# A change to a kernel

A Trainium2 kernel in raw Bass. Each change is traced through the code before it is run; then its result is given, and at the end why.

## The inputs

From the reference program:

~~~python
D_MODEL = 1024
BATCH = 1
SEQ = 512
DEPTH = 1
CHUNK = 64
EPS = 1e-6
FFN_DIM = 2816
GLA_HEADS = 4
GLA_DK = D_MODEL // 2
GLA_DV = D_MODEL
GLA_HK = GLA_DK // GLA_HEADS
GLA_HV = GLA_DV // GLA_HEADS
GLA_GK_RANK = 16
GLA_GATE_NORM = 16.0
SSM_D_INNER = 2 * D_MODEL
SSM_HEADDIM = 64
SSM_HEADS = SSM_D_INNER // SSM_HEADDIM
SSM_GROUPS = 8
SSM_HPG = SSM_HEADS // SSM_GROUPS
SSM_DSTATE = 128
SSM_CONV = 4
SSM_CONV_DIM = SSM_D_INNER + 2 * SSM_GROUPS * SSM_DSTATE
ATT_HEADS = 16
ATT_HD = D_MODEL // ATT_HEADS
ATT_W = ATT_HEADS * ATT_HD
ATT_LEFT_CHUNKS = 8
ATT_MAX_REL = 256
N_BRANCH = 3
IN_SIZES = (GLA_DK, GLA_DK, GLA_DV, GLA_DV, GLA_GK_RANK, SSM_D_INNER, SSM_CONV_DIM, SSM_HEADS, ATT_W, ATT_W, ATT_W, N_BRANCH * D_MODEL)
N_IN = sum(IN_SIZES)
kernel_name = 'hybrid_gla_ssd_chunkattn_macaron'
F32 = jnp.float32
~~~

The reference program's inputs, by name, type and shape:

~~~text
x: float32 [1, 512, 1024]
ffn1_norm: float32 [1, 1024]
ffn1_w_gate: float32 [1, 1024, 2816]
ffn1_w_up: float32 [1, 1024, 2816]
ffn1_w_down: float32 [1, 2816, 1024]
mix_norm: float32 [1, 1024]
w_in: float32 [1, 1024, 15408]
gla_w_gk: float32 [1, 16, 512]
gla_b_gk: float32 [1, 512]
gla_norm: float32 [1, 256]
ssm_conv_w: float32 [1, 4, 4096]
ssm_conv_b: float32 [1, 4096]
ssm_dt_bias: float32 [1, 32]
ssm_A_log: float32 [1, 32]
ssm_D: float32 [1, 32]
ssm_norm: float32 [1, 2048]
attn_rel_bias: float32 [1, 513, 16]
gate_bias: float32 [1, 3072]
w_branch_gla: float32 [1, 1024, 1024]
w_branch_ssm: float32 [1, 2048, 1024]
w_branch_attn: float32 [1, 1024, 1024]
w_out: float32 [1, 1024, 1024]
ffn2_norm: float32 [1, 1024]
ffn2_w_gate: float32 [1, 1024, 2816]
ffn2_w_up: float32 [1, 1024, 2816]
ffn2_w_down: float32 [1, 2816, 1024]
final_norm: float32 [1024]
~~~

## The kernel

This version passes the check below. Parts that the changes do not touch are left out, as marked.

~~~python
from contextlib import ExitStack
import numpy as np
import concourse.bass as bass
from concourse import mybir
F32 = mybir.dt.float32
F32R = mybir.dt.float32r
ALU = mybir.AluOpType
ACT = mybir.ActivationFunctionType
P = 128
T = 512
D = 1024
KT = D // P
FFN = 2816
FT = FFN // P
TT = T // P
CH = 64
NCH = T // CH
# ... lines 18 to 75 left out
ROUND = {
    "scalar": {
        "conv_begun": 4, "conv_tanh": 4, "x_copied": 1, "b_copied": 1, "decay_exp": 1, "z_tanh": 2,
        "ssm_squares": 4, "ssm_scaled_act": 2, "ssm_hi": 2,
# ... lines 80 to 82 left out
    "vector": {
        "conv_const": 1, "group_const": 1, "group_norm": 1, "seg_ready": 1, "xdt_ready": 1, "xte_ready": 1, "cb_masked": 1,
        "m_ready": 1, "conv_done": 4, "ssm_chain": 13, "ssm_y": 4, "ssm_scaled": 2, "ssm_lo": 2,
# ... lines 86 to 90 left out
    "tensor": {
        "xb_turned": 1, "cb_done": 1, "u_done": 2, "intra_done": 1, "inter_done": 1,
        "ssm_turned": 1,
# ... lines 94 to 98 left out
def after(name, r, j=0):
    return PER[name] * (r + 1) + j + 1
def last(name, r):
    return PER[name] * (r + 1) + PER[name] if not isinstance(r, int) or r >= 0 else PER[name]
def build(nc, a, out):
    ctx = ExitStack()
    with ctx:
# ... lines 106 to 170 left out
        NH = sb("NH", [P, KT, T], F32R)
        NL = sb("NL", [P, KT, T], F32R)
# ... lines 173 to 175 left out
        XT = sb("XT", [P, 2, T], F32, w)
        BT = sb("BT", [P, T], F32, w)
        CT = sb("CT", [P, T], F32, w)
# ... lines 179 to 197 left out
        SS = sb("SS", [P, NCH, 256], F32, w)
        ST = sb("ST", [P, 256], F32, w)
        Y = sb("Y", [P, TT, 256], F32, w)
# ... lines 201 to 213 left out
        GS = sb("GS", [P, NCH, 256], F32, w)
        GO = sb("GO", [P, TT, 256], F32, w)
        EL = sb("EL", [P, NCH], F32, w)
# ... lines 217 to 247 left out
        G = ctx.enter_context(nc.psum_tensor("G", [P, 3, T], F32))
        I01 = ctx.enter_context(nc.psum_tensor("I01", [P, 2 * T], F32))
        I2 = ctx.enter_context(nc.psum_tensor("I2", [P, T], F32))
        I34 = ctx.enter_context(nc.psum_tensor("I34", [P, 2 * T], F32))
        kept_rows = nc.dram_tensor("kept_rows", (2, TT * HS, CH), F32, kind="Internal").ap()
        sems = {}
# ... lines 254 to 257 left out
        split_hi, split_lo, slab_done = sem("split_hi"), sem("split_lo"), sem("slab_done")
# ... lines 259 to 340 left out
        def _(pool):
# ... lines 342 to 366 left out
                pool.wait_ge(norm_var, 4 + half_no)
                cols = slice(2 * half_no, 2 * half_no + 2)
                nc.gpsimd.tensor_tensor(rstd4[:, cols], var4[:, cols], minus_half[:, cols], ALU.pow).then_inc(norm_rstd, 1)
            def norm(k):
                pool.wait_ge(norm_var, k + 1)
                nc.gpsimd.tensor_tensor(rstd4[:, 0:TT], var4[:, 0:TT], minus_half[:, 0:TT], ALU.pow).then_inc(norm_rstd, 1)
            def ssm(g):
                pool.wait_ge(sems["ssm_squares"], last("ssm_squares", g))
                pool.wait_ge(sems["ssm_scaled"], last("ssm_scaled", g - 1))
                pool.wait_ge(sems["ssm_scaled_act"], last("ssm_scaled_act", g - 1))
                inc(nc.gpsimd.tensor_tensor(var4[:, 0:TT], ss4[:], four_eps[:], ALU.add), "ssm_var")
                pool.wait_ge(sems["ssm_var"], after("ssm_var", g))
                inc(nc.gpsimd.tensor_tensor(rstd4[:, 0:TT], var4[:, 0:TT], minus_half[:, 0:TT], ALU.pow), "ssm_rstd")
            def gla(hd):
                pool.wait_ge(sems["gla_var"], after("gla_var", hd))
                inc(nc.gpsimd.tensor_tensor(rstd4[:, 0:TT], var4[:, 0:TT], minus_half[:, 0:TT], ALU.pow), "gla_rstd")
            def ffn(f):
                def tile(ft, t):
                    pool.wait_ge(gate_ready, FT * f + ft + 1)
                    nc.gpsimd.tensor_tensor(hid[:, t, :], hid[:, t, :], rms[:], ALU.mult).then_inc(gate_rms, 1)
                tile(0, 0)
                with pool.Fori(0, FT // 3) as i:
                    for t in range(3):
                        tile(3 * i + t + 1, (t + 1) % 3)
            norm(0)
            pool.wait_ge(wgk_landed, 3 * 16)
            nc.gpsimd.tensor_copy(WGK[:], wgk_raw).then_inc(wgk_split, 1)
            pool.wait_ge(wgk_split, 1)
            nc.gpsimd.tensor_tensor(WGK[32:64, :], wgk_raw[32:64, :], WGK[32:64, :].bitcast(F32),
                                    ALU.subtract).then_inc(wgk_split, 1)
            pool.wait_ge(wgk_split, 2)
            ffn(0)
            norm(1)
            with pool.Fori(0, NG - 1) as i:
                ssm(i)
            ssm(NG - 1)
            pool.wait_ge(sems["ssm_lo"], last("ssm_lo", NG - 1))
            nc.gpsimd.memset(RM[:], 1.0).then_inc(gk_pool, 1)
            pool.wait_ge(gk_pool, 1)
            nc.gpsimd.memset(RM[:].rearrange("p (c t) -> p c t", t=CH)[:, :, 0:1], 0.0).then_inc(gk_pool, 1)
            for hd in range(HG - 1):
                gla(hd)
            k_last = At(W_GLA + 6 * (HG - 1) + 3)
            pool.wait_ge(g_free[k_last.slot], k_last.read)
            for s in range(2):
                nc.gpsimd.memset(bias[0:CH, s, T - CH:T], MASKED).then_inc(bias_masked, 1)
            gla(HG - 1)
            norm(2)
            ffn(1)
            norm_last(0)
            norm_last(1)
        @block.tensor
        def _(pe):
            mm = nc.tensor.matmul
            pe.wait_ge(consts, 1)
            for _ in range(WARM):
                mm(I2[:, 0:P], ones[:], ones[:], start=True, stop=True)
            for name, k in ROUND["tensor"].items():
# ... lines 425 to 441 stand in the diff
                if piece == (4 if fresh else 0):
                    need_slab(n)
                which, k0 = piece // 2, piece % 2 * 4
                W, R = ((WH, RH), (WH, RL), (WL, RH))[which]
                for k in range(k0, k0 + 4):
                    ins = mm(dst, slab(W, n)[:, k * P:(k + 1) * P], R[:, k, :], start=piece == 0 and k == 0,
                             stop=piece == 5 and k == KT - 1)
                if piece == 5:
                    ins.then_inc(slab_done, 1)
            def fm_fresh(dst, n, stage, source=(UH, UL, uh_ready, ul_ready), before=None):
                RH, RL, hi_ready, lo_ready = source
                need_slab(n)
                for k in range(KT):
                    if before is not None and k == KT - 2:
                        before()
                    pe.wait_ge(hi_ready, 8 * stage + k + 1)
                    mm(dst, slab(WH, n)[:, k * P:(k + 1) * P], RH[:, k, :], start=k == 0, stop=False)
                    mm(dst, slab(WL, n)[:, k * P:(k + 1) * P], RH[:, k, :], start=False, stop=False)
                    pe.wait_ge(lo_ready, 8 * stage + k + 1)
                    ins = mm(dst, slab(WH, n)[:, k * P:(k + 1) * P], RL[:, k, :], start=False, stop=k == KT - 1)
                ins.then_inc(slab_done, 1)
            def fm_first(dst, n):
                pe.wait_ge(split_hi, n.value + 1)
                for k in range(AHEAD):
                    pe.wait_ge(uh_ready, k + 1)
                    mm(dst, slab(WH, n)[:, k * P:(k + 1) * P], UH[:, k, :], start=k == 0, stop=False)
                for k in range(AHEAD):
                    pe.wait_ge(ul_ready, k + 1)
                    mm(dst, slab(WH, n)[:, k * P:(k + 1) * P], UL[:, k, :], start=False, stop=False)
                need_slab(n)
                for k in range(AHEAD):
                    mm(dst, slab(WL, n)[:, k * P:(k + 1) * P], UH[:, k, :], start=False, stop=False)
                for k in range(AHEAD, KT):
                    pe.wait_ge(uh_ready, k + 1)
                    mm(dst, slab(WH, n)[:, k * P:(k + 1) * P], UH[:, k, :], start=False, stop=False)
                    mm(dst, slab(WL, n)[:, k * P:(k + 1) * P], UH[:, k, :], start=False, stop=False)
                    pe.wait_ge(ul_ready, k + 1)
                    ins = mm(dst, slab(WH, n)[:, k * P:(k + 1) * P], UL[:, k, :], start=False, stop=k == KT - 1)
                ins.then_inc(slab_done, 1)
            def tm_tile(n, wn, j, thirds=range(3), source=(NH, NL)):
                if j == 0 and thirds[0] == 0:
                    need_slab(n)
                    need_slab(n + 1)
                dst = G[:, (wn + j // 2).slot, (j % 2) * 256:(j % 2 + 1) * 256]
                for which in thirds:
                    U, W = ((source[0], WH), (source[1], WH), (source[0], WL))[which]
                    for k in range(KT):
                        ins = mm(dst, U[:, k, j * P:(j + 1) * P],
                                 slab(W, n + k // 4)[:, (k % 4) * 256:(k % 4 + 1) * 256],
                                 start=which == 0 and k == 0, stop=which == 2 and k == KT - 1)
                if j == TT - 1 and which == 2:
                    ins.then_inc(slab_done, 2)
            def bank_free(wn):
                pe.wait_ge(g_free[wn.slot], wn.free)
            def bank_read(wn):
                pe.wait_ge(g_free[wn.slot], wn.read)
            def norm_total(k):
                pe.wait_ge(acc_updated, RES0 + 8 * k + 8)
# ... lines 500 to 526 left out
            def last_half(half_no, steps):
                n0 = N_DOWN2 + 3 * (KT - 1)
                dst = (I01[:, T:T + 256], I34[:, 0:256])[half_no]
                for c, which in steps:
                    n, (k0, k1) = At(n0 + c), DOWN_K[c]
                    need_slab(n)
                    W, R = ((WH, HH), (WH, HL), (WL, HH))[which]
                    for k in range(k0, k1):
                        ins = mm(dst, slab(W, n)[:, (k - k0) * P:(k - k0 + 1) * P], R[:, k, HALVES[half_no]],
                                 start=(c, which) == (0, 0) and k == 0, stop=(c, which) == (2, 2) and k == k1 - 1)
# ... lines 537 to 543 left out
            def ffn(f):
                n0, nd = (N_FFN1, N_DOWN1) if f == 0 else (N_FFN2, N_DOWN2)
                def tile(ft, n):
                    pe.wait_ge(hid_ready, FT * f + ft + 1)
                    fm(G[:, n.slot, :], n, UH, UL)
                    pe.wait_ge(gate_scaled, FT * f + ft + 1)
                    fm(G[:, (n + 1).slot, :], n + 1, UH, UL)
# ... lines 551 to 557 left out
                if f == 0:
# ... lines 559 to 565 left out
                    fm(I01[:, 0:T], n + 3, UH, UL)
                    fm(I01[:, T:], n + 4, UH, UL)
                    fm(I34[:, T:], n + 5, UH, UL)
# ... lines 569 to 581 left out
                def down(m, t, c, n):
# ... lines 583 to 586 left out
                    blocks(I01[:, t * T:(t + 1) * T], n, *DOWN_K[c], HH, HL, c == 0, c == 2).then_inc(slab_done, 1)
# ... lines 588 to 591 left out
                if f:
                    for c in range(3):
                        down(KT - 2, 0, c, At(nd + 3 * (KT - 2) + c))
                    pe.wait_ge(h_updated, 8 * 2 + KT)
                    steps = [(c, which) for c in range(3) for which in range(3)]
                    last_half(0, steps).then_inc(last_done, 1)
                    last_half(1, steps[:2])
                    first_sums()
                    last_half(1, steps[2:4])
                    spread_half(0)
                    last_half(1, steps[4:]).then_inc(last_done, 1)
            def half(c):
                return slice(CH * (c % 2), CH * (c % 2) + CH)
            def dt_turn():
                bank_read(At(0))
                for j in range(TT):
                    ins = nc.tensor.transpose(I01[:, j * 32:(j + 1) * 32], dtv[LR_ROWS:P, j * P:(j + 1) * P],
                                              ident[LR_ROWS:P, LR_ROWS:P])
                ins.then_inc(dt_pe, 1)
            def dt_sums():
                pe.wait_ge(dt_dve, DA_READY)
                da = SC[:, 0:4, :].rearrange("p j h -> p (j h)")
                mm(I34[:, 0:128], upto_t[:], da, start=True, stop=True)
                mm(I34[:, 128:256], after_r[:].bitcast(F32), da, start=True, stop=True)
                for c in range(NCH):
                    o = (T if c % 2 else 256) + 32 * (c // 2)
                    ins = mm(I34[:, o:o + 32], ones[half(c), :], SC[half(c), c // 2, :], start=True, stop=True)
                ins.then_inc(dt_pe, 1)
            def ssm_turn(g):
                pe.wait_ge(sems["conv_done"], last("conv_done", g))
                pe.wait_ge(sems["ssm_lo"], last("ssm_lo", g - 1))
                pe.wait_ge(sems["cb_masked"], last("cb_masked", g - 1))
                for j in range(TT):
                    for f in range(2):
                        nc.tensor.transpose(I01[:, j * 256 + f * P:j * 256 + (f + 1) * P],
                                            XT[:, f, j * P:(j + 1) * P], ident[:])
                for j in range(TT):
                    ins = nc.tensor.transpose(I2[:, j * P:(j + 1) * P], BT[:, j * P:(j + 1) * P], ident[:])
                inc(ins, "xb_turned")
            def rows_turn():
                pe.wait_ge(dt_act, 7)
                nc.tensor.transpose(I34[:, 0:P], SC[:, 24:28, :].rearrange("p j h -> p (j h)"),
                                    ident[:]).then_inc(rows_turned, 1)
            def ssm_cb_u(g):
                pe.wait_ge(sems["b_copied"], after("b_copied", g))
                for c in range(NCH):
                    ins = mm(I2[half(c), (c // 2) * CH:(c // 2 + 1) * CH], BT[:, c * CH:(c + 1) * CH],
                             CT[:, c * CH:(c + 1) * CH], start=True, stop=True)
                inc(ins, "cb_done")
                pe.wait_ge(sems["xte_ready"], after("xte_ready", g))
                pe.wait_ge(sems["xdt_ready"], after("xdt_ready", g))
                pe.wait_ge(sems["x_copied"], after("x_copied", g))
                for c in range(4):
                    ins = mm(update(c), BK[half(c), c // 2, :], XTE[half(c), c // 2, :],
                             start=True, stop=True)
                inc(ins, "u_done")
                pe.wait_ge(rows_copied, 1)
                pe.wait_ge(sems["ssm_y"], after("ssm_y", g - 1, 0))
                for c in range(4, 7):
# ... lines 651 to 656 stand in the diff
                        for s in (half(0), half(1)):
                            ins = mm(I01[s, j * 256 + rr * CH:j * 256 + (rr + 1) * CH], M[s, j, rr, :],
                                     XDT[s, j, rr * CH:(rr + 1) * CH], start=True, stop=True)
                inc(ins, "intra_done")
# ... lines 661 to 668 stand in the diff
            def turn_back(src, dst, ready, g, done):
                for name in ready:
                    pe.wait_ge(sems[name], last(name, g))
                for f in range(2):
                    for j in range(TT):
# ... lines 674 to 685 stand in the diff
                        bank_free(wn + t)
                        bank_free(wn + t + 1)
                        for j in range(TT):
                            tm_tile(n + t, wn + t, j)
                            between.get(u + j, lambda: None)()
                        t, u = t + 2, u + 4
            def output(n, wn, RH, RL):
                bank_free(wn)
                fm(G[:, wn.slot, :], n, RH, RL)
            def output_half(n, wn, half_no):
                if half_no == 0:
                    bank_free(wn)
                need_slab(n)
                blocks(G[:, wn.slot, :], n, half_no * KT, half_no * KT + KT, SH, SL, half_no == 0,
                       half_no == 1).then_inc(slab_done, 1)
            def output_part(n, wn, k0, k1, RH, RL, begin, end, block0=0):
                for which, (W, R) in enumerate(((WH, RH), (WH, RL), (WL, RH))):
                    for k in range(k0, k1):
                        b = block0 + k - k0
                        ins = mm(G[:, wn.slot, :], slab(W, n)[:, b * P:(b + 1) * P], R[:, k, :],
                                 start=begin and which == 0 and k == k0, stop=end and which == 2 and k == k1 - 1)
                if end:
                    ins.then_inc(slab_done, 1)
            pe.wait_ge(consts, N_CONSTS)
            ffn(0)
            fm_fresh(G[:, 0, :], At(N_SMALL), 1, before=lambda: norm_total(1))
            n, wn = At(N_SSM), At(W_SSM)
            bank_free(wn)
            for piece in range(6):
                fm_piece(G[:, wn.slot, :], n, UH, UL, piece)
                if piece == 0:
                    norm_spread(1)
            bank_free(wn + 1)
            fm(G[:, (wn + 1).slot, :], n + 1, UH, UL)
            dt_turn()
            for t in (2, 3):
                bank_free(wn + t)
                fm(G[:, (wn + t).slot, :], n + t, UH, UL)
            bank_free(wn + 4)
            bank_free(wn + 5)
            for j in range(TT):
                tm_tile(n + 4, wn + 4, j, source=(UH, UL))
            dt_sums()
            pe.wait_ge(uh_ready, 24)
# ... lines 730 to 741 stand in the diff
            ssm_turn(g)
# ... lines 743 to 750 stand in the diff
            turn_back(Y, I01, ("ssm_scaled", "ssm_scaled_act"), g, "ssm_turned")
            need_slab(n + 5)
            output_part(n + 5, wn + 3, KT, 2 * KT - 2, SH, SL, False, False)
            pe.wait_ge(sems["ssm_lo"], last("ssm_lo", NG - 1))
            pe.wait_ge(lr_ready, 1)
            pe.wait_ge(wgk_split, 2)
            for hd in range(HG):
                dst = (I01[:, 0:T], I01[:, T:], I34[:, 0:T], I34[:, T:])[hd]
                ins = mm(dst, WGK[:, hd * P:(hd + 1) * P], LR[:], start=True, stop=True)
            ins.then_inc(gk_pe, 1)
            output_part(n + 4, wn + 1, 2 * KT - 2, 2 * KT, SH, SL, False, True, KT - 2)
            output_part(n + 5, wn + 3, 2 * KT - 2, 2 * KT, SH, SL, False, True, KT - 2)
            with pe.Fori(0, 2) as i:
                for t in range(3):
                    n, wn = At(N_MERGE1 + 6 + 3 * t, i, 9), At(W_MERGE1 + 4 + 2 * t, i, 6)
                    output(n, wn, NH, NL)
                    output_half(n + 1, wn + 1, 0)
                    output_half(n + 2, wn + 1, 1)
            def gla_a(hd):
                pe.wait_ge(sems["gla_qh"], after("gla_qh", hd))
                bank_read(At(W_GLA + 6 * hd + 3))
                for c in range(NCH):
                    ins = mm(I2[half(c), (c // 2) * CH:(c // 2 + 1) * CH], KH[:, c * CH:(c + 1) * CH],
                             QH[:, c * CH:(c + 1) * CH], start=True, stop=True)
                inc(ins, "gla_a_done")
                pe.wait_ge(sems["gla_lo"], last("gla_lo", hd - 1))
                for j in range(TT):
                    ins = nc.tensor.transpose(I34[:, j * P:(j + 1) * P], KT_[:, j * P:(j + 1) * P], ident[:])
                inc(ins, "gla_kt_turned")
            def gla_u(hd):
                pe.wait_ge(sems["gla_kt_copied"], after("gla_kt_copied", hd))
                for s in range(2):
                    bank_read(At(W_GLA + 6 * hd + 1 + s))
                pe.wait_ge(sems["gla_o_ready"], last("gla_o_ready", hd - 1))
                for c in range(4):
                    ins = mm(update(c), KK[half(c), c // 2, :], GV[half(c), c // 2, :],
                             start=True, stop=True)
                inc(ins, "gla_u_done")
                for c in range(4, 7):
                    ins = mm(update(c), KK[half(c), c // 2, :], GV[half(c), c // 2, :],
                             start=True, stop=True)
                inc(ins, "gla_u_done")
            def gla_o(hd):
                pe.wait_ge(sems["gla_a_masked"], after("gla_a_masked", hd))
                pe.wait_ge(sems["gla_chain"], last("gla_chain", hd))
                pe.wait_ge(sems["gla_qt"], after("gla_qt", hd))
                for c in range(NCH):
                    j, s = c // 2, half(c)
                    mm(I01[s, j * 256:(j + 1) * 256], QT[:, c * CH:(c + 1) * CH], GS[:, c, :], start=j % 2 == 0,
                       stop=False, skip_group_check=True)
                for c in range(NCH):
                    j, s = c // 2, half(c)
                    ins = mm(I01[s, j * 256:(j + 1) * 256], GA[s, j, :], GV[s, j, :], start=False, stop=True,
                             skip_group_check=True)
                inc(ins, "gla_o_done")
            GLA_KINDS = ("fm", "tm", "fm", "tm")
            project(At(N_GLA), At(W_GLA), GLA_KINDS, {})
            pe.wait_ge(gk_dve, GK_EVICTED)
            for hd in range(HG - 1):
                project(At(N_GLA + 6 * (hd + 1)), At(W_GLA + 6 * (hd + 1)), GLA_KINDS, {
                    0: lambda: gla_a(hd), 1: lambda: gla_u(hd), 4: lambda: gla_o(hd),
                    8: lambda: turn_back(GO, I34, ("gla_o_ready",), hd, "gla_turned")})
            def att_s(q, f):
# ... lines 814 to 819 left out
                for e, i, which in SCORE_ORDER:
                    if (e, i, which) == (0, 1, 0):
                        pe.wait_ge(sems["att_s_mid"], after("att_s_mid", q, f))
                    Q, K = ((AQH, AKH), (AQL, AKH), (AQH, AKL))[which]
                    h2 = half(e)
                    ins = mm(head_psum(e, P_OFF[i], (i + 1) * P), Q[h2, f, i * P:(i + 1) * P], K[h2, f, 0:(i + 1) * P],
                             start=which == 0, stop=which == 2)
                    if (e, i, which) == (1, 1, 2):
                        inc(ins, "att_s_mid")
                inc(ins, "att_s")
            def turn_blocks(e, blocks):
                for b in blocks:
# ... lines 832 to 856 left out
            def att_pieces(q, begin, end):
                for k in range(begin, end):
                    if q == NQ:
                        merge2_piece(k)
                    elif k < 24:
# ... lines 862 to 864 left out
                        fm_piece(G[:, wn.slot, :], n, NH, NL, k % 6)
# ... lines 866 to 873 left out
            for begin, end, then in (
                    (0, 6, lambda: gla_a(hd)), (6, 10, lambda: gla_u(hd)), (10, 18, lambda: gla_o(hd)),
                    (18, 28, lambda: turn_back(GO, I34, ("gla_o_ready",), hd, "gla_turned"))):
                att_pieces(0, begin, end)
                then()
            att_pieces(0, 28, PIECES)
            BRANCH = ((NH, NL), (GH, GL), (NH, NL), (AH, AL))
# ... lines 881 to 908 left out
            for m in range(1, KT):
                pe.wait_ge(h_updated, 8 + m + 1)
                fm(I01[:, (m % 2) * T:(m % 2 + 1) * T], At(N_OUT + m), MH, ML)
# ... lines 912 to 917 left out
        def _(act):
# ... lines 919 to 926 left out
            def hi(n):
# ... lines 928 to 930 left out
                if n.k >= RING:
                    act.wait_ge(slab_done, n.value - RING + 1)
# ... lines 933 to 1033 left out
            def conv_begin(p, t, n, wn, weights=True):
# ... lines 1035 to 1037 left out
                else:
                    act.wait_ge(slab_done, n.value + 1)
# ... lines 1040 to 1051 left out
            def raw_z(n, wn):
                act.wait_ge(slab_done, n.value + 2)
# ... lines 1054 to 1061 left out
            def z_tanh(p, n, wn):
                act.wait_ge(slab_done, n.value + 2)
# ... lines 1064 to 1067 left out
            def ssm_copy_exp(g, n=None):
# ... lines 1069 to 1076 left out
                act.wait_ge(sems["u_done"], last("u_done", g - 1))
                inc(nc.scalar.copy(BK[:].rearrange("p j c -> p (j c)"), I2[:]), "b_copied")
                if n is not None:
                    hi(n)
            def squares(src, dump, dst, name, g, scale=1.0):
                for j in range(TT):
                    act.wait_ge(sems[name], after(name, g, j - 1))
                    inc(A(dump[:], src(j), ACT.Square, scale=scale, accum_out=dst[:, j:j + 1]), name)
            def ssm_squares(g):
                act.wait_ge(sems["ssm_y"], last("ssm_y", g))
                act.wait_ge(sems["ssm_chain"], last("ssm_chain", g))
                squares(lambda j: Y[:, j, :], ssm_dump, ss4, "ssm_squares", g, 1.0 / 16)
            def ssm_scale(g):
                act.wait_ge(sems["ssm_rstd"], last("ssm_rstd", g))
                for j in range(TT // 2):
                    inc(A(Y[:, j, :], Y[:, j, :], ACT.Copy, scale=rstd4[:, j:j + 1]), "ssm_scaled_act")
            def evict_hi(src, dstH, k0, scale, turned, g, name):
                act.wait_ge(sems[turned], last(turned, g))
                for f in range(2):
                    inc(A(dstH[:, bass.ds(k0 + f, 1), :].rearrange("p a t -> p (a t)"), src[:, f * T:(f + 1) * T],
# ... lines 1097 to 1099 left out
            def gate_tanh(wn, slot, n, col):
                act.wait_ge(slab_done, n.value + 1)
# ... lines 1102 to 1118 left out
            for m in range(KT):
# ... lines 1120 to 1122 left out
                nc.scalar.copy(NH[:, m, :], un[:, m, :]).then_inc(uh_ready, 1)
# ... lines 1124 to 1127 left out
            def ssm_first():
# ... lines 1129 to 1146 left out
                for s in range(2):
                    act.wait_ge(z_scaled, 2 * s + 2)
                    inc(A(Y[:, 2 * s:2 * s + 2, :], ZS[:, 2 * s:2 * s + 2, :], ACT.Tanh, scale=0.5), "z_tanh")
# ... lines 1150 to 1152 left out
            def ssm_round(p, n, wn, inner, not_last=True):
                first = isinstance(p, int) and p == 1
                for t in range(4):
# ... lines 1156 to 1159 left out
                    if t == 0 and not first:
                        ssm_copy_exp(inner, n + 3)
# ... lines 1162 to 1165 left out
                    if t == 3:
                        ssm_squares(inner)
                    conv_tanh(p, t, wn + t)
                ssm_scale(inner)
# ... lines 1170 to 1173 left out
                evict_hi(I01, SH, 2 * inner, ssm_norm_cols, "ssm_turned", inner, "ssm_hi")
# ... lines 1175 to 1191 left out
            evict_hi(I01, SH, 2 * g, ssm_norm_cols, "ssm_turned", g, "ssm_hi")
# ... lines 1193 to 1218 left out
            def gla_proj(p, n, wn, inner):
                act.wait_ge(slab_done, n.value + 1)
# ... lines 1221 to 1223 left out
                if inner is not None:
                    act.wait_ge(sems["gla_kt_turned"], after("gla_kt_turned", inner))
                    inc(nc.scalar.copy(KK[:].rearrange("p j c -> p (j c)"), I34[:, 0:T]), "gla_kt_copied")
                gla_exps(p)
                act.wait_ge(slab_done, n.value + 3)
# ... lines 1229 to 1234 left out
                if inner is not None:
                    gla_squares(inner)
                act.wait_ge(slab_done, n.value + 4)
                hi(n + 6)
                act.wait_ge(slab_done, n.value + 6)
# ... lines 1240 to 1243 left out
                if inner is not None:
                    evict_hi(I34, GH, 2 * inner, gla_norm_cols, "gla_turned", inner, "gla_hi")
# ... lines 1246 to 1258 left out
            def att_out(q, t, n, wn):
                act.wait_ge(slab_done, n.value + t + 1)
# ... lines 1261 to 1264 left out
            def att_v(q, n, wn):
                act.wait_ge(slab_done, n.value + 6)
# ... lines 1267 to 1356 left out
        def _(dve):
# ... lines 1358 to 1410 left out
            def residual(m, k, n, bank, scale):
                dve.wait_ge(slab_done, n.value + 1)
                V.scalar_tensor_tensor(tile_of(h, m), I01[:, bank * T:(bank + 1) * T], scale, tile_of(h, m),
                                       ALU.mult, ALU.add).then_inc(h_updated, 1)
            def ffn(f):
                n0, nd = (N_FFN1, N_DOWN1) if f == 0 else (N_FFN2, N_DOWN2)
                def tile(ft, n, t):
# ... lines 1418 to 1429 left out
                    dve.wait_ge(slab_done, n.value + 1)
# ... lines 1431 to 1434 left out
                    dve.wait_ge(slab_done, n.value + 2)
# ... lines 1436 to 1514 left out
            def raw_evict(t, n, wn):
                dve.wait_ge(slab_done, n.value + 1)
                V.tensor_tensor(raw_x(t), G[:, wn.slot, :], rms[:], ALU.mult).then_inc(g_free[wn.slot], 1)
            def norm_mixer():
# ... lines 1519 to 1521 left out
                def scaled_lo(m):
                    dve.wait_ge(uh_ready, 16 + m + 1)
                    V.tensor_tensor(NL[:, m, :], un[:, m, :], NH[:, m, :].bitcast(F32),
# ... lines 1525 to 1591 left out
            def conv_silu(p, t):
# ... lines 1593 to 1598 left out
                dst = (XT[:, 0, :], XT[:, 1, :], BT[:], CT[:])[t]
                inc(V.scalar_tensor_tensor(dst, TH[:, t % 2, :], 1.0, CV[:, t % 2, :], ALU.add, ALU.mult), "conv_done")
# ... lines 1601 to 1621 left out
            def ssm_m(g):
                dve.wait_ge(sems["cb_masked"], after("cb_masked", g))
                dve.wait_ge(sems["decay_exp"], after("decay_exp", g))
                inc(V.tensor_tensor(M[:], M[:], CBM[:].unsqueeze(2).to_broadcast([P, TT, HPG, CH]), ALU.mult),
                    "m_ready")
            def ssm_chain(g):
# ... lines 1628 to 1630 left out
                for c in range(7):
                    u = update(c)
                    dve.wait_ge(sems["u_done"], after("u_done", g, 0 if c < 4 else 1))
                    if c == 0:
                        inc(V.tensor_copy(SS[:, 1, :], u), "ssm_chain")
                        k += 1
                    else:
                        dve.wait_ge(sems["ssm_chain"], after("ssm_chain", g, k - 1))
                        inc(V.tensor_tensor(heads(ST[:]), heads(SS[:, c, :]), bc(gsc[:, 16 + c, :], CH), ALU.mult),
                            "ssm_chain")
                        k += 1
                        dve.wait_ge(sems["ssm_chain"], after("ssm_chain", g, k - 1))
                        inc(V.tensor_tensor(SS[:, c + 1, :], ST[:], u, ALU.add), "ssm_chain")
                        k += 1
                assert k == PER["ssm_chain"]
            def ssm_y(g):
                dve.wait_ge(sems["inter_done"], after("inter_done", g))
                dve.wait_ge(sems["ssm_turned"], last("ssm_turned", g - 1))
                yf = Y[:].rearrange("p j c -> p (j c)")
# ... lines 1650 to 1658 left out
            def ssm_scale(g):
                dve.wait_ge(sems["ssm_rstd"], last("ssm_rstd", g))
                for j in range(TT // 2, TT):
                    inc(V.tensor_scalar(Y[:, j, :], Y[:, j, :], rstd4[:, j:j + 1], None, ALU.mult), "ssm_scaled")
            def evict_lo(src, dH, dL, k0, scale, hi_name, g, name):
                for f in range(2):
                    dve.wait_ge(sems[hi_name], after(hi_name, g, f))
                    inc(V.scalar_tensor_tensor(tile_of(dL, k0 + f), src[:, f * T:(f + 1) * T], scale[f],
                                               tile_of(dH, k0 + f).bitcast(F32), ALU.mult, ALU.subtract), name)
            def take_output(wn, gate_wn, n, slot, nt):
                dve.wait_ge(g_free[gate_wn.slot], gate_wn.read)
                dve.wait_ge(slab_done, n.value + 1)
                dst = gate_th[:, slot, :] if nt is None else tile_of(merged, nt)
                V.scalar_tensor_tensor(dst, gate_th[:, slot, :], 1.0, G[:, wn.slot, :],
# ... lines 1673 to 1681 left out
                if kind == 3:
                    dve.wait_ge(mh_ready, nt + 1)
                    V.scalar_tensor_tensor(tile_of(ML, nt), tile_of(merged, nt), 0.5, tile_of(MH, nt).bitcast(F32),
                                           ALU.mult, ALU.subtract).then_inc(ml_ready, 1)
                lo(n + 3)
            def merge2_head(k):
                nt, kind = MERGE2_HEAD[k]
                gate = MERGE2_HEAD.index((nt, kind - kind % 2))
                merge2_part(nt, kind, At(N_MERGE2 + k), At(W_MERGE2 + k), At(W_MERGE2 + gate))
            dve.wait_ge(cst_landed, 16)
            V.tensor_scalar(half_gate_bias[:], cst[:, C_GATE:C_GATE + 3 * KT], 0.5, None,
                            ALU.mult).then_inc(half_bias, 1)
            for m in range(AHEAD):
                raw_lo(m, 0)
            lo(At(0))
            for m in range(AHEAD, KT):
                raw_lo(m, 0)
            lo(At(1))
            dve.wait_ge(squared, 2)
            V.tensor_tensor(acc[:], sq[:, 0, :], sq[:, 1, :], ALU.add).then_inc(acc_updated, 2)
            for m in range(2, KT):
                accumulate(m, 0, m % 4)
                if m == 3:
                    lo(At(2))
            ffn(0)
            norm_mixer()
            def ssm_first():
                n, wn = At(N_SSM), At(W_SSM)
                conv_silu(0, 1)
                conv_taps(0, 2, n + 2, wn + 2)
                conv_taps(0, 3, n + 3, wn + 3)
                conv_silu(0, 2)
                conv_silu(0, 3)
                conv_consts(1)
                group_norm(0)
                lo(n + 7)
                dt_to_end()
                group_scalars(0)
                conv_taps(1, 0, n + 6, wn + 6)
                ssm_x(0)
                lo(n + 8)
            def first_z():
                for s in range(2):
                    z = ZS[:, 2 * s:2 * s + 2, :]
                    dve.wait_ge(sems["z_tanh"], after("z_tanh", 0, s))
                    V.scalar_tensor_tensor(z, Y[:, 2 * s:2 * s + 2, :], 1.0, z, ALU.add, ALU.mult).then_inc(z_gated, 1)
                dve.wait_ge(z_gated, 2)
            def ssm_round(p, n, wn, inner):
                first = isinstance(p, int)
                if not first:
                    conv_consts(p)
                    group_norm(inner)
                for t in range(4):
                    if t or not first:
                        conv_taps(p, t, n + t, wn + t)
                    if t == 0 and not first:
                        ssm_x(inner)
# ... lines 1739 to 1746 stand in the diff
                    if t == 1 and first:
                        first_z()
                    if t == 2:
                        ssm_y(inner)
                decay_logs(p)
                ssm_scale(inner)
                z_silu(p, wn + 4)
                lo(n + 7)
                evict_lo(I01, SH, SL, 2 * inner, ssm_norm_cols, "ssm_hi", inner, "ssm_lo")
                group_scalars(p)
                lo(n + 8)
            ssm_norm_cols = [ggrp[:, f:f + 1] for f in range(2)]
            gla_norm_cols = [cst[:, C_GN + f:C_GN + f + 1] for f in range(2)]
            ssm_first()
            ssm_round(1, At(N_SSM + 6), At(W_SSM + 6), 0)
            with dve.Fori(0, NG - 2) as i:
                taps_n[0] = 0
                taps_base[0] = 8 * i + 16
                ssm_round(i + 2, At(N_SSM + 12, i, 6), At(W_SSM + 12, i, 6), i + 1)
            g = NG - 1
            n, wn = At(N_MERGE1), At(W_MERGE1)
            group_norm(g)
# ... lines 1769 to 1776 stand in the diff
            ssm_scale(g)
            evict_lo(I01, SH, SL, 2 * g, ssm_norm_cols, "ssm_hi", g, "ssm_lo")
            lo(n + 6)
            take_output(wn + 1, wn, n + 4, 0, 0)
            lo(n + 7)
            take_output(wn + 3, wn + 2, n + 5, 1, 1)
            lo(n + 8)
            dve.wait_ge(gk_pe, 1)
            for hd in range(HG):
                src = (I01[:, 0:T], I01[:, T:], I34[:, 0:T], I34[:, T:])[hd]
                V.tensor_scalar(BB[:, hd, :], src, cst[:, C_GB + hd:C_GB + hd + 1], None, ALU.add).then_inc(gk_dve, 1)
                dve.wait_ge(gk_dve, 2 * hd + 1)
                V.scalar_tensor_tensor(EX[:, hd, :], BB[:, hd, :], -1.0, BB[:, hd, :], ALU.mult,
                                       ALU.max).then_inc(gk_dve, 1)
            for i in range(2):
                for t in range(3):
                    n, wn = At(N_MERGE1 + 6 + 3 * t + 9 * i), At(W_MERGE1 + 4 + 2 * t + 6 * i)
                    lo(n + 3)
                    lo(n + 4)
                    take_output(wn + 1, wn, n + 2, (2 + t) % 3, 3 * i + t + 2)
                    lo(n + 5)
            k = 2 * HG
            assert k == GK_EVICTED
            dve.wait_ge(gk_pool, 2)
            for hd in range(HG):
                dve.wait_ge(gk_act, 2 * hd + 2)
                V.scalar_tensor_tensor(TB[:, hd % 2, :], BB[:, hd, :], 0.0, EX[:, hd, :], ALU.min,
                                       ALU.subtract).then_inc(gk_dve, 1)
                k += 1
                dve.wait_ge(gk_dve, k)
                V.tensor_tensor_scan(BB[:, hd, :], RM[:], TB[:, hd % 2, :], 0.0, ALU.mult, ALU.add).then_inc(gk_dve, 1)
                k += 1
                dve.wait_ge(gk_dve, k)
            V.memset(GS[:, 0, :], 0.0).then_inc(gk_dve, 1)
            def chunks(ap):
                return ap.rearrange("p (c t) -> p c t", t=CH)
            def gla_proj(p, n, wn, inner):
                dve.wait_ge(sems["gla_exp"], last("gla_exp", p - 1))
                b3 = chunks(BB[:, p, :])
                inc(V.tensor_tensor(chunks(TB[:, 0, :]), b3, bc(b3[:, :, CH // 2], CH), ALU.subtract), "gla_t")
                inc(V.tensor_tensor(chunks(TB[:, 1, :]), bc(b3[:, :, CH - 1], CH), b3, ALU.subtract), "gla_t")
                lo(n + 3)
                if inner is not None:
                    gla_a_chain(inner)
                dve.wait_ge(sems["gla_exp"], after("gla_exp", p))
                dve.wait_ge(g_free[wn.slot], wn.read)
                dve.wait_ge(sems["gla_a_done"], last("gla_a_done", p - 1))
                inc(V.scalar_tensor_tensor(QH[:], QR[:], GLA_SCALE, EX[:, 0, :], ALU.mult, ALU.mult), "gla_qh")
                dve.wait_ge(sems["gla_o_done"], last("gla_o_done", p - 1))
                inc(V.scalar_tensor_tensor(QT[:], QR[:], GLA_SCALE, EX[:, 2, :], ALU.mult, ALU.mult), "gla_qt")
                lo(n + 4)
                lo(n + 5)
                if inner is not None:
                    gla_out(inner)
                dve.wait_ge(slab_done, n.value + 4)
                dve.wait_ge(sems["gla_kt_turned"], last("gla_kt_turned", p - 1))
                inc(V.tensor_tensor(KH[:], G[:, (wn + 3).slot, :], EX[:, 1, :], ALU.mult), "gla_kh")
# ... lines 1834 to 1843 left out
                if inner is not None:
                    evict_lo(I34, GH, GL, 2 * inner, gla_norm_cols, "gla_hi", inner, "gla_lo")
# ... lines 1846 to 1898 left out
            def att_qk_lo(q, t):
                n, wn = At(N_ATT + 6 * q + t), At(W_ATT + 6 * q + t)
                kind, f = t % 2, t // 2
                dve.wait_ge(slab_done, n.value + 1)
# ... lines 1903 to 1965 left out
def score_order():
    starts = []
    for e, tiles in enumerate(((3, 2, 1, 0), (1, 3, 2, 0))):
        at = 0
        for i in tiles:
            for which in range(3):
                starts.append((at, e, i, which))
                at += (i + 1) * P
    return tuple((e, i, which) for at, e, i, which in sorted(starts, key=lambda s: s[:2]))
# ... lines 1975 to 1983 left out
def down_slabs(w):
    t = fm_slabs(w)
    out = np.zeros((t.shape[0], 3, P, SLAB), np.float32)
    for c, (k0, k1) in enumerate(DOWN_K):
        out[:, c, :, 0:(k1 - k0) * P] = t[:, :, k0 * P:k1 * P]
# ... lines 1989 to 2062 left out
~~~

## The check

Each version is built for the chip and then run in the instruction-level simulator with its race detector on. The run must end, and the outputs must be finite and agree with the reference within bounds. A version can fail by a data race, a semaphore race, a deadlock, NaN or inf, wrong values, a read of memory that it has not written, or a refusal by the build. The simulator fills memory that was never written with NaN and refuses most reads of bytes that still belong to an earlier tile. The race detector takes semaphore waits and drains, with what follows from them, as order. Queue order serves between TensorE's matmuls and transposes, except in the row-tile case below; on another engine it does not order a compute instruction's write after an earlier compute instruction's read, whatever the distance. It also counts as data races, when nothing orders them, two engines on one PSUM bank and 32-partition quadrant, reads included; two matmuls from different row tiles of one tiling mode into one bank and quadrant; and two Pool instructions in which different Q7 cores both read or both write the same 16 partitions, the cores being counted from each operand's start partition. A wait on an engine's compute instruction covers its earlier compute instructions. Most reads of SBUF or PSUM bytes last written under another tensor's name are refused, padding included.

## Change 1, to the kernel above

~~~diff
--- before.py
+++ after.py
@@ -425,17 +425,19 @@
                 pe.sem_inc(sems[name], k)
             def need_slab(n):
                 pe.wait_ge(split_lo, n.value + 1)
-            def blocks(dst, n, k0, k1, RH, RL, begin, end):
+            def blocks(dst, n, k0, k1, RH, RL, begin, end, before_last=None):
                 ins = None
                 for which, (W, R) in enumerate(((WH, RH), (WH, RL), (WL, RH))):
                     for k in range(k0, k1):
+                        if before_last is not None and which == 2 and k == k1 - 1:
+                            before_last()
                         ins = mm(dst, slab(W, n)[:, (k - k0) * P:(k - k0 + 1) * P], R[:, k, :],
                                       start=begin and which == 0 and k == k0,
                                       stop=end and which == 2 and k == k1 - 1)
                 return ins
-            def fm(dst, n, RH, RL):
+            def fm(dst, n, RH, RL, before_last=None):
                 need_slab(n)
-                blocks(dst, n, 0, KT, RH, RL, True, True).then_inc(slab_done, 1)
+                blocks(dst, n, 0, KT, RH, RL, True, True, before_last).then_inc(slab_done, 1)
             def fm_piece(dst, n, RH, RL, piece, fresh=False):
                 if fresh and piece == 0:
                     pe.wait_ge(split_hi, n.value + 1)
@@ -651,6 +653,9 @@
                     ins = mm(update(c), BK[half(c), c // 2, :], XTE[half(c), c // 2, :],
                              start=True, stop=True)
                 inc(ins, "u_done")
+            def intra_inputs(g):
+                pe.wait_ge(sems["m_ready"], after("m_ready", g))
+                pe.wait_ge(sems["ssm_chain"], after("ssm_chain", g, 6))
             def ssm_intra(g):
                 for j in range(TT):
                     for rr in range(HPG):
@@ -661,8 +666,6 @@
             def ssm_inter(g):
                 pe.wait_ge(sems["ssm_chain"], last("ssm_chain", g))
                 for c in range(NCH):
-                    if c == NCH - 2:
-                        pe.wait_ge(sems["m_ready"], after("m_ready", g))
                     ins = mm(I34[half(c), (c // 2) * 256:(c // 2 + 1) * 256], CT[:, c * CH:(c + 1) * CH],
                              SS[:, c, :], start=True, stop=True)
                 inc(ins, "inter_done")
@@ -674,12 +677,12 @@
                         ins = nc.tensor.transpose(dst[:, f * T + j * P:f * T + (j + 1) * P],
                                                   src[:, j, f * P:(f + 1) * P], ident[:])
                 inc(ins, done)
-            def project(n, wn, kinds, between):
+            def project(n, wn, kinds, between, before_last={}):
                 t = u = 0
                 for kind in kinds:
                     if kind == "fm":
                         bank_free(wn + t)
-                        fm(G[:, (wn + t).slot, :], n + t, NH, NL)
+                        fm(G[:, (wn + t).slot, :], n + t, NH, NL, before_last.get(u))
                         between.get(u, lambda: None)()
                         t, u = t + 1, u + 1
                     else:
@@ -730,12 +733,14 @@
             pe.wait_ge(ul_ready, 24)
             SSM_KINDS = ("fm", "fm", "fm", "fm", "tm")
             project(At(N_SSM + 6), At(W_SSM + 6), SSM_KINDS, {
-                0: lambda: (ssm_turn(0), rows_turn()), 1: lambda: ssm_cb_u(0), 3: lambda: (ssm_inter(0), ssm_intra(0)),
-                7: lambda: turn_back(Y, I01, ("ssm_scaled", "ssm_scaled_act"), 0, "ssm_turned")})
+                0: lambda: (ssm_turn(0), rows_turn()), 1: lambda: ssm_cb_u(0), 3: lambda: (ssm_intra(0), ssm_inter(0)),
+                7: lambda: turn_back(Y, I01, ("ssm_scaled", "ssm_scaled_act"), 0, "ssm_turned")},
+                {3: lambda: intra_inputs(0)})
             with pe.Fori(1, NG - 1) as i:
                 project(At(N_SSM + 6, i, 6), At(W_SSM + 6, i, 6), SSM_KINDS, {
-                    0: lambda: ssm_turn(i), 1: lambda: ssm_cb_u(i), 3: lambda: (ssm_inter(i), ssm_intra(i)),
-                    7: lambda: turn_back(Y, I01, ("ssm_scaled", "ssm_scaled_act"), i, "ssm_turned")})
+                    0: lambda: ssm_turn(i), 1: lambda: ssm_cb_u(i), 3: lambda: (ssm_intra(i), ssm_inter(i)),
+                    7: lambda: turn_back(Y, I01, ("ssm_scaled", "ssm_scaled_act"), i, "ssm_turned")},
+                {3: lambda: intra_inputs(i)})
             g = NG - 1
             n, wn = At(N_MERGE1), At(W_MERGE1)
             output(n, wn, NH, NL)
@@ -743,8 +748,9 @@
             output_half(n + 1, wn + 1, 0)
             ssm_cb_u(g)
             output(n + 2, wn + 2, NH, NL)
+            intra_inputs(g)
+            ssm_intra(g)
             ssm_inter(g)
-            ssm_intra(g)
             output_half(n + 3, wn + 3, 0)
             need_slab(n + 4)
             output_part(n + 4, wn + 1, KT, 2 * KT - 2, SH, SL, False, False)
@@ -1739,8 +1745,8 @@
                     lo(n + t + 3)
                     if t == 1:
                         ssm_cb(inner)
+                        ssm_m(inner)
                         ssm_chain(inner)
-                        ssm_m(inner)
                     conv_silu(p, t)
                     if t == 0 and first:
                         decay_logs(0)
@@ -1769,8 +1775,8 @@
             lo(n + 3)
             ssm_x(g)
             ssm_cb(g)
+            ssm_m(g)
             ssm_chain(g)
-            ssm_m(g)
             lo(n + 4)
             ssm_y(g)
             lo(n + 5)
~~~

### Trace

1. The diff, in order.
 - `blocks` and `fm` gain `before_last`, called before the matmul with `which == 2` and `k == k1 - 1`. This touches the PE stream and the `G` banks.
 - New `intra_inputs(g)`: waits `m_ready` at `after(g)` and `ssm_chain` at `after(g, 6)`.
 - `ssm_inter` loses its `m_ready` wait at `c == NCH - 2`.
 - `project` gains a `before_last` dictionary keyed by `u`.
 - The two SSM `project` calls run intra, then inter, after `u = 3`, with `intra_inputs` inside that fm.
 - The tail for `g = NG - 1` calls `intra_inputs`, `ssm_intra`, `ssm_inter`.
 - On VectorE, in two places, `ssm_m` moves ahead of `ssm_chain`.

2. The plumbing. `project` runs kinds fm, fm, fm, fm, tm with `u` = 0, 1, 2, 3, 4, so key 3 is the fourth fm, slab `n + 3`. `fm` passes the callable on as the eighth argument of `blocks`. The other `blocks` callers (`down`, `output_half`) leave it None. With `k0 = 0, k1 = 8` the 24th matmul is preceded by the two waits. It carries `stop` and, later, `slab_done`. A wait inside an open accumulation group writes nothing to PSUM, so the group in `G` keeps its bits.

3. Which PSUM does `ssm_intra` overwrite, and who still reads it? It writes `I01[s, j*256 + rr*CH : ...]`, all 1024 columns, both banks. Before that, `I01` held the turned X, then some of the `update(c)` blocks. The body of `update` is left out. The waits in `ssm_cb_u` place it: `x_copied`, `xte_ready`, `xdt_ready` stand before `c` = 0..3, and four blocks of 256 columns fill `I01`. `rows_copied` and `ssm_y` part 0 stand before `c` = 4..6, and `rows_turn` had filled `I34[:, 0:P]`. So 0..3 lie in `I01` and 4..6 in `I34`.

4. Does index 6 of `ssm_chain` cover the reads of updates 0 to 3? By hand: `c = 0` copies u0 with increment 0. `c = 1` has the multiply as 1 and the add reading u1 as 2. `c = 2` gives 3 and 4, `c = 3` gives 5 and 6. `after("ssm_chain", g, 6)` is 13(g+1) + 7: the preset of 13, earlier rounds, and seven of this round. For `g = 0` that is 20; for `g = 3`, 59. The seventh increment belongs to the add that reads u3, and a wait on it covers the earlier ones. Later chain steps read only 4..6, in other banks than `I01`. The reads of X in `I01` were waited for in `ssm_cb_u`. No bank conflict in `I01` follows.

5. `ssm_inter` writes `I34`, where 4..6 lie. It still begins with `pe.wait_ge(sems["ssm_chain"], last("ssm_chain", g))`, 13(g+1) + 13, so the last add, reading u6 and writing `SS[:, 7, :]`, is done. Both the PSUM overwrite and the read of `SS` are closed by that line.

6. Operands of intra: `M` and `XDT`. `M` is made by `ssm_m`, and the wait for `m_ready` at `after(g)` now sits before the fm's last matmul, ahead of every intra matmul. In the tail it is called directly. `XDT` was waited for by `xdt_ready` in `ssm_cb_u`. The removed wait in `ssm_inter` guarded only intra, since inter reads `CT` and `SS`.

7. Can row tiles clash? Intra puts K = 64 row halves into the matching partition half, so each quadrant gets one row tile. The updates before it in `I01` used row halves with 128 output partitions, but they completed before the chain's reads that PE waited for. Inter is K = 128 into another tensor. Order between intra and the updates is through VectorE, not just the queue.

8. Deadlock: fm 3 no longer completes until VectorE has finished `ssm_m` and seven chain steps. Does anything ahead of them on VectorE need `slab_done` of `n + 3`? In `ssm_round` the preceding work is t = 0 and t = 1: `conv_taps` on `n` and `n + 1`, `ssm_x`, `lo(n + 3)`, `lo(n + 4)`, `conv_silu(p, 0)`, `ssm_cb`. The bodies of `conv_taps` and `lo` are partly left out. `lo(n + 4)` needs `hi(n + 4)`, which waits `slab_done` at `n + 4 - RING + 1`. `tm_tile` holds two slabs at once, so `RING` is at least 2 and that is at most `n + 3`, meaning fm `n + 2` done. PE reaches that before fm 3. `decay_exp` comes from ScalarE, in lines left out. For the first round, VectorE's `lo(n + 8)` in `ssm_first` is the project's slab 2. `cb_done` and both `u_done` are issued after fm 1.

9. The tail: `output(n + 2)` ends, then PE waits. VectorE has `lo(n + 3)`, `ssm_x`, `ssm_cb`, `ssm_m`, `ssm_chain` before `lo(n + 4)`, and none of these names a slab of PE's future. No cycle.

10. `ssm_m` before `ssm_chain`: it waits `cb_masked` at `after(g)` and `decay_exp` at `after(g)`, both met without the chain. It reads `CBM` and rewrites `M`; the chain touches `SS`, `ST`, `gsc` and the updates. No shared bytes. Chain waits are on its own semaphore with `k - 1`, unaffected.

11. `intra_done` used to imply inter and the whole chain, and now it does not; `inter_done` now implies both. Who could lose an order? VectorE's `ssm_y(g)` starts with `inter_done` at `after(g)`, which reaches back to the full chain, `m_ready` and intra. So the later VectorE writes of `SS`, `ST`, `CBM`, `CT` (`conv_silu(p, 3)` comes after `ssm_y` at t = 2) and `gsc` (`group_scalars` later still) are ordered. ScalarE's next rewrite of `M` comes after its `ssm_squares`, which waits `ssm_y` and `ssm_chain` at `last`, so intra's reads of `M` are behind it.

12. The left-out middle of `ssm_y` reads the intra and inter results. Its opening wait on `inter_done` comes after intra on PE, whose matmuls complete in program order by the Trainium skill's TensorE page. So those reads are ordered whatever further wait follows. `ssm_turned` guards `Y` as before.

13. Semaphores: the new threshold is raised by VectorE's serial chain on top of the presets, each step waiting for the previous one, so just one increment can meet it. Summing up, the riskiest new access is intra's write to `I01` while the chain is still running. It is closed by `pe.wait_ge(sems["ssm_chain"], after("ssm_chain", g, 6))`. What remains open is the unseen body of `update` and the start of ScalarE's `ssm_first`. The forecast is that the version runs clean.

Verdict before the run: it passes the check (chance of passing: 88 in 100).

### Result

The version passed the check. It also gave the right result on a Trainium2 chip.

## Why change 1 passed

A near version failed with a data race:

~~~text
PsumBankConflict: PSUM bank conflict (core 0): PE WRITE(I01) and the earlier DVE READ(I01) both use PSUM bank 3, partitions 0-31, and nothing orders them: the earlier instruction is DVE instruction #266 and engine PE is only synchronized with DVE instructions through #265.
Prior Instruction I-8733 : DVE TensorCopy wait:S[u_done]>=3 out=[dt.float32@SS_set+256:[[2048, 128], [1, 256]]] in=[dt.float32@I01_set:[[1024, 128], [1, 256]]]  update:S[ssm_chain]++1
[cut]
~~~

From that version to this one:

~~~diff
--- before.py
+++ after.py
@@ -656,4 +656,5 @@
             def intra_inputs(g):
                 pe.wait_ge(sems["m_ready"], after("m_ready", g))
+                pe.wait_ge(sems["ssm_chain"], after("ssm_chain", g, 6))
             def ssm_intra(g):
                 for j in range(TT):
@@ -1775,6 +1776,6 @@
             ssm_x(g)
             ssm_cb(g)
+            ssm_m(g)
             ssm_chain(g)
-            ssm_m(g)
             lo(n + 4)
             ssm_y(g)
~~~

The riskiest point is PSUM `I01`. `ssm_intra` fills all 1024 of its columns, while `ssm_chain` still copies and adds updates 0 to 3 from it. Before the change `ssm_inter` ran first and its `last("ssm_chain", g)` put the whole chain ahead of intra. With the order reversed, and `ssm_m` ahead of the chain on VectorE, `m_ready` says nothing about the chain's reads. `pe.wait_ge(sems["ssm_chain"], after("ssm_chain", g, 6))` restores the order: the seventh increment is the add that reads update 3, 13·1 + 7 = 20 for `g = 0`. The later updates are covered by the `last` wait kept in `ssm_inter`.

The near version lacks that line. Its message names DVE #266, a TensorCopy from `I01` offset 0 into `SS+256`, which is the `c == 0` copy; its `u_done>=3` is `after("u_done", 0, 0)` = 2 + 1. PE knew VectorE only through #265, likely `ssm_m`. The PE write in bank 3 is likely intra's first. The message's rule is that two engines on one bank and quadrant need an order, and the Trainium skill's PSUM page says such a collision is a hardware error. The near version was not run on a chip as far as is printed.

The trace in hindsight. The forecast was right. Steps 3 and 4 decided it, matching increment 6 to the read of update 3. Step 9 is false in "none of these names a slab of PE's future": `lo(n + 3)` does, since `output_half(n + 3, wn + 3, 0)` follows `intra_inputs(g)`; what closes it is that the split waits `slab_done` at `n.value - RING + 1`, at most n + 2 with RING at least 2, already reached. Step 8's list of preceding work omits `conv_consts`, `group_norm` and, in the first round, `decay_logs(0)`. Step 2 miscounts: `before_last` is the ninth argument of `blocks`, not the eighth. Step 10's account of the chain's waits leaves out those on `u_done`, which the move does not affect either. Steps 3, 4 and 5 inferred `update` from waits, its body being left out; the message confirms `update(0)` at `I01` offset 0. Steps 8, 11 and 12 also rested on left-out lines. The pass settles the doubts about `update` and `ssm_first` for this check.

To carry over. When TensorE work is moved ahead of a step whose wait also protected its output banks, find which VectorE reads of those banks that wait covered, and check that a remaining wait reaches the last of them.
